# Slot assignment of the assignment one-hots in the MoE routing stage

A Trainium2 kernel in Tile, reviewed for correctness before it was run.

## The reference

~~~python
import jax, jax.numpy as jnp
from jax import lax
import numpy as np
D_MODEL = 1024
BATCH = 1
SEQ = 512
DEPTH = 2
HEAD_DIM = 64
A_HEADS = 8
A_KV_HEADS = 2
B_GROUPS = ((128, 1), (512, 4), (2048, 16))
B_HEADS_PER_GROUP = 4
B_HEADS = len(B_GROUPS) * B_HEADS_PER_GROUP
GRID_W = 64
ROPE_THETA = 10000.0
Q_BLOCK = 128
N_EXPERTS = 16
N_GROUPS = 4
EXPERTS_PER_GROUP = N_EXPERTS // N_GROUPS
TOP_K = 2
D_EXPERT = 256
LN_EPS = 1e-5
RMS_EPS = 1e-6
DN_ALPHA = (2.0 * DEPTH) ** 0.25
DN_BETA = (8.0 * DEPTH) ** -0.25
A_Q = A_HEADS * HEAD_DIM
A_KV = A_KV_HEADS * HEAD_DIM
B_W = B_HEADS * HEAD_DIM
B_OUT = B_HEADS_PER_GROUP * HEAD_DIM
N_IN = A_Q + 2 * A_KV + 3 * B_W + 2 * D_MODEL
IN_SPLITS = (A_Q, A_Q + A_KV, A_Q + 2 * A_KV, A_Q + 2 * A_KV + B_W,
             A_Q + 2 * A_KV + 2 * B_W, A_Q + 2 * A_KV + 3 * B_W)
kernel_name = "hybrid_gqa_dilated_moe_encoder"
def _layer_norm(x, g=None, b=None):
    xf = x.astype(jnp.float32)
    mu = jnp.mean(xf, -1, keepdims=True)
    var = jnp.mean(jnp.square(xf - mu), -1, keepdims=True)
    y = (xf - mu) * lax.rsqrt(var + LN_EPS)
    if g is not None:
        y = y * g.astype(jnp.float32) + b.astype(jnp.float32)
    return y.astype(x.dtype)
def _rms_norm(x, g):
    xf = x.astype(jnp.float32)
    y = xf * lax.rsqrt(jnp.mean(jnp.square(xf), -1, keepdims=True) + RMS_EPS)
    return (y * g.astype(jnp.float32)).astype(x.dtype)
def _axial_rope_tables(seq):
    rows = seq // GRID_W
    row = jnp.repeat(jnp.arange(rows), GRID_W).astype(jnp.float32)
    col = jnp.tile(jnp.arange(GRID_W), rows).astype(jnp.float32)
    axis_dim = HEAD_DIM // 2
    inv = ROPE_THETA ** (-jnp.arange(0, axis_dim, 2, dtype=jnp.float32) / axis_dim)
    ang = jnp.concatenate([row[:, None] * inv, col[:, None] * inv], -1)
    return jnp.cos(ang), jnp.sin(ang)
def _apply_rope(x, cos, sin):
    xf = x.astype(jnp.float32).reshape(x.shape[:-1] + (HEAD_DIM // 2, 2))
    x0, x1 = xf[..., 0], xf[..., 1]
    c = cos[None, :, None, :]
    s = sin[None, :, None, :]
    out = jnp.stack([x0 * c - x1 * s, x0 * s + x1 * c], -1).reshape(x.shape)
    return out.astype(x.dtype)
def _alibi_slopes(n):
    return jnp.exp2(-8.0 * jnp.arange(1, n + 1, dtype=jnp.float32) / n)
def _global_gqa(q, k, v):
    b, s = q.shape[0], q.shape[1]
    rep = A_HEADS // A_KV_HEADS
    nblk = s // Q_BLOCK
    scale = HEAD_DIM ** -0.5
    qb = q.reshape(b, nblk, Q_BLOCK, A_KV_HEADS, rep, HEAD_DIM).transpose(1, 0, 2, 3, 4, 5)
    def block(qi):
        sc = jnp.einsum('bqgrd,bkgd->bgrqk', qi, k).astype(jnp.float32) * scale
        p = jax.nn.softmax(sc, axis=-1)
        return jnp.einsum('bgrqk,bkgd->bqgrd', p.astype(v.dtype), v)
    o = lax.map(block, qb)
    return o.transpose(1, 0, 2, 3, 4, 5).reshape(b, s, A_Q)
def _dilated_group(q, k, v, window, dilation, slopes):
    b, s, h = q.shape[0], q.shape[1], q.shape[2]
    reach = window // (2 * dilation)
    offs = dilation * jnp.arange(-reach, reach + 1)
    nblk = s // Q_BLOCK
    scale = HEAD_DIM ** -0.5
    qb = q.reshape(b, nblk, Q_BLOCK, h, HEAD_DIM).transpose(1, 0, 2, 3, 4)
    starts = jnp.arange(nblk) * Q_BLOCK
    bias = -slopes[:, None] * jnp.abs(offs).astype(jnp.float32)[None, :]
    def block(args):
        qi, t0 = args
        pos = t0 + jnp.arange(Q_BLOCK)[:, None] + offs[None, :]
        valid = (pos >= 0) & (pos < s)
        idx = jnp.clip(pos, 0, s - 1)
        kg = jnp.take(k, idx, axis=1)
        vg = jnp.take(v, idx, axis=1)
        sc = jnp.einsum('bqhd,bqkhd->bhqk', qi, kg).astype(jnp.float32) * scale + bias[None, :, None, :]
        sc = jnp.where(valid[None, None], sc, -jnp.inf)
        lse = jax.nn.logsumexp(sc, axis=-1)
        p = jnp.exp(sc - lse[..., None])
        o = jnp.einsum('bhqk,bqkhd->bqhd', p.astype(v.dtype), vg)
        return o, lse.transpose(0, 2, 1)
    o, lse = lax.map(block, (qb, starts))
    o = o.transpose(1, 0, 2, 3, 4).reshape(b, s, h, HEAD_DIM)
    lse = lse.transpose(1, 0, 2, 3).reshape(b, s, h)
    return o, lse
def _mixer(h, w_in, qn_g, kn_g, w_pa, w_pb, w_o, cos, sin, slopes):
    b, s, _ = h.shape
    proj = h @ w_in
    qa, ka, va, qd, kd, vd, gates = jnp.split(proj, IN_SPLITS, axis=-1)
    qa = _apply_rope(_rms_norm(qa.reshape(b, s, A_HEADS, HEAD_DIM), qn_g), cos, sin)
    ka = _apply_rope(_rms_norm(ka.reshape(b, s, A_KV_HEADS, HEAD_DIM), kn_g), cos, sin)
    va = va.reshape(b, s, A_KV_HEADS, HEAD_DIM)
    out_a = _global_gqa(qa, ka, va)
    qd = qd.reshape(b, s, B_HEADS, HEAD_DIM)
    kd = kd.reshape(b, s, B_HEADS, HEAD_DIM)
    vd = vd.reshape(b, s, B_HEADS, HEAD_DIM)
    outs, lses = [], []
    for g, (window, dilation) in enumerate(B_GROUPS):
        sl = slice(g * B_HEADS_PER_GROUP, (g + 1) * B_HEADS_PER_GROUP)
        o, l = _dilated_group(qd[:, :, sl], kd[:, :, sl], vd[:, :, sl], window, dilation, slopes[sl])
        outs.append(o)
        lses.append(l)
    wts = jax.nn.softmax(jnp.stack(lses, 0), axis=0)
    out_b = jnp.sum(wts[..., None].astype(h.dtype) * jnp.stack(outs, 0), 0).reshape(b, s, B_OUT)
    g_a, g_b = jnp.split(jax.nn.sigmoid(gates), 2, axis=-1)
    merged = g_a * (out_a @ w_pa) + g_b * (out_b @ w_pb)
    return merged @ w_o
def _moe(h, w_router, router_bias, w_gate, w_up, w_down):
    b, s, d = h.shape
    t = h.reshape(b * s, d)
    scores = jax.nn.sigmoid((t @ w_router).astype(jnp.float32))
    sel = scores + router_bias.astype(jnp.float32)
    grp_score = jnp.sum(lax.top_k(sel.reshape(-1, N_GROUPS, EXPERTS_PER_GROUP), TOP_K)[0], -1)
    best = jnp.argmax(grp_score, axis=-1)
    in_group = (jnp.arange(N_EXPERTS) // EXPERTS_PER_GROUP)[None, :] == best[:, None]
    _, idx = lax.top_k(jnp.where(in_group, sel, -jnp.inf), TOP_K)
    top_s = jnp.take_along_axis(scores, idx, axis=-1)
    gate = top_s / jnp.sum(top_s, -1, keepdims=True)
    combine = jnp.sum(jax.nn.one_hot(idx, N_EXPERTS, dtype=jnp.float32) * gate[..., None], 1)
    hg = jnp.einsum('td,edf->tef', t, w_gate)
    hu = jnp.einsum('td,edf->tef', t, w_up)
    act = jax.nn.silu(hg) * hu * combine[..., None].astype(t.dtype)
    y = jnp.einsum('tef,efd->td', act, w_down)
    return y.reshape(b, s, d)
def setup_inputs(seed: int = 0) -> dict:
    key = jax.random.key(seed)
    ks = jax.random.split(key, 24)
    f32 = jnp.float32
    n = lambda k, shape, sc: jax.random.normal(k, shape, f32) * sc
    d = D_MODEL
    return {
        "x": n(ks[0], (BATCH, SEQ, d), 1.0),
        "c": n(ks[1], (BATCH, d), 1.0),
        "w_ada": n(ks[2], (DEPTH, d, 6 * d), 0.5 * d ** -0.5),
        "b_ada": n(ks[3], (DEPTH, 6 * d), 0.02),
        "w_in": n(ks[4], (DEPTH, d, N_IN), d ** -0.5),
        "q_norm_g": 1.0 + n(ks[5], (DEPTH, HEAD_DIM), 0.02),
        "k_norm_g": 1.0 + n(ks[6], (DEPTH, HEAD_DIM), 0.02),
        "w_branch_a": n(ks[7], (DEPTH, A_Q, d), A_Q ** -0.5),
        "w_branch_b": n(ks[8], (DEPTH, B_OUT, d), B_OUT ** -0.5),
        "w_out": n(ks[9], (DEPTH, d, d), DN_BETA * d ** -0.5),
        "ln1_g": 1.0 + n(ks[10], (DEPTH, d), 0.02),
        "ln1_b": n(ks[11], (DEPTH, d), 0.02),
        "w_router": n(ks[12], (d, N_EXPERTS), d ** -0.5),
        "router_bias": n(ks[13], (N_EXPERTS,), 0.01),
        "w_exp_gate": n(ks[14], (DEPTH, N_EXPERTS, d, D_EXPERT), d ** -0.5),
        "w_exp_up": n(ks[15], (DEPTH, N_EXPERTS, d, D_EXPERT), d ** -0.5),
        "w_exp_down": n(ks[16], (DEPTH, N_EXPERTS, D_EXPERT, d), DN_BETA * D_EXPERT ** -0.5),
        "ln2_g": 1.0 + n(ks[17], (DEPTH, d), 0.02),
        "ln2_b": n(ks[18], (DEPTH, d), 0.02),
    }
def reference(x, c, w_ada, b_ada, w_in, q_norm_g, k_norm_g, w_branch_a, w_branch_b, w_out,
              ln1_g, ln1_b, w_router, router_bias, w_exp_gate, w_exp_up, w_exp_down, ln2_g, ln2_b):
    s = x.shape[1]
    cos, sin = _axial_rope_tables(s)
    slopes = _alibi_slopes(B_HEADS)
    cond = jax.nn.silu(c)
    for l in range(DEPTH):
        mod = cond @ w_ada[l] + b_ada[l]
        sh1, sc1, g1, sh2, sc2, g2 = [m[:, None, :] for m in jnp.split(mod, 6, axis=-1)]
        h = _layer_norm(x) * (1.0 + sc1) + sh1
        mix = _mixer(h, w_in[l], q_norm_g[l], k_norm_g[l], w_branch_a[l], w_branch_b[l],
                     w_out[l], cos, sin, slopes)
        x = _layer_norm(DN_ALPHA * x + g1 * mix, ln1_g[l], ln1_b[l])
        h = _layer_norm(x) * (1.0 + sc2) + sh2
        ffn = _moe(h, w_router, router_bias, w_exp_gate[l], w_exp_up[l], w_exp_down[l])
        x = _layer_norm(DN_ALPHA * x + g2 * ffn, ln2_g[l], ln2_b[l])
    return x
_drawn_inputs = setup_inputs
def setup_inputs(seed=0):
    import zlib
    import numpy as np
    out = dict(_drawn_inputs(seed))
    spreads = {}
    factors = {'b_ada': 4.042, 'q_norm_g': 25.739, 'k_norm_g': 25.245, 'router_bias': 3.338}
    for name, (base, spread) in spreads.items():
        noise = np.random.default_rng([zlib.crc32(name.encode()), seed]).standard_normal(out[name].shape)
        drawn = base * np.exp(spread * noise) if base else spread * noise
        out[name] = __import__('jax').numpy.asarray(drawn.astype(out[name].dtype))
    for name, factor in factors.items():
        out[name] = (out[name] * factor).astype(out[name].dtype)
    return out
~~~

## The kernel before

This version deadlocked:

~~~text
DeadlockException: Deadlock detected!
Tile raw_5944 (needed by I-5945, InstDMACopy from kernel.py::159) is waiting for a slot of tag 'raw' (without tag= or offset=, a tile's tag is its name) of pool 'wp' (bufs=4); all of that tag's slots are held by raw_4826, raw_4828, raw_4830, raw_4832.
Tile rt_we_5402 (needed by I-5403, InstTensorTensor from kernel.py::1054) is waiting for a slot of tag 'rt_we' (without tag= or offset=, a tile's tag is its name) of pool 'sm' (bufs=1); all of that tag's slots are held by rt_we_5389.
Tile ow_4974 (needed by I-4963, BassTileConditionalBlock from kernel.py::1062) is waiting for a slot of tag 'sc' of pool 'sp' (bufs=5); only 1 of that tag's slots is held (by ats_4908), but this control-flow block can't start until as many are free as its body uses.
Tile raw8_5687 (needed by I-5688, InstDMACopy from kernel.py::159) is waiting for a slot of tag 'e8' of pool 'ep' (bufs=5); all of that tag's slots are held by raw8_4842, raw8_5087, raw8_5090, raw8_5092, raw8_5094.
If the tiles on a line above must be live at the same time, raise bufs= for their tag or give some of them another tag.
  line 1236, in kernel: with tile.TileContext(nc) as tc:
~~~

Parts that the change does not touch are left out, as marked.

~~~python
from contextlib import ExitStack
import numpy as np
import concourse.bass as bass
import concourse.tile as tile
from concourse import mybir
F32 = mybir.dt.float32
F32R = mybir.dt.float32r
BF16 = mybir.dt.bfloat16
I32 = mybir.dt.int32
AF = mybir.ActivationFunctionType
OP = mybir.AluOpType
X = mybir.AxisListType.X
PSUM = bass.MemoryType.PSUM
DRAM = bass.MemoryType.DRAM
P = 128
S = 512
D = 1024
NT = S // P
DEPTH = 2
HD = 64
NE = 16
NG = 4
CAP = 128
ALPHA = float((2.0 * DEPTH) ** 0.25)
LN_EPS = 1e-5
RMS_EPS = 1e-6
NEG = -1.0e30
_COLS = {}
def constants():
# ... lines 30 to 40 left out
    col = np.tile(np.arange(64), S // 64).astype(np.float32)
# ... lines 42 to 63 left out
    add("iota", np.tile(p, (P, 1)))
# ... lines 65 to 70 left out
def build(tc, A, out):
    nc = tc.nc
    with ExitStack() as es:
        pool = lambda **k: es.enter_context(tc.tile_pool(**k))
# ... lines 75 to 83 left out
        V, ACT, PE, PO, SY = nc.vector, nc.scalar, nc.tensor, nc.gpsimd, nc.sync
        def f4(name, shape, dt=F32):
            return fp.tile([P] + list(shape), dt, tag="f4", name=name)
        def e8(name, shape, dt=F32):
            return ep.tile([P] + list(shape), dt, tag="e8", name=name)
        def sc(name, shape, dt=F32, p=P):
            return sp.tile([p] + list(shape), dt, tag="sc", name=name)
        def small(name, shape, dt=F32, bufs=4, p=P):
            return sm.tile([p] + list(shape), dt, tag=name, name=name, bufs=bufs)
        def pmm(shape, name="mm"):
            return ps.tile(shape, F32, tag="mm", name=name, bufs=2)
        def ptp(shape, name="tp", dt=F32):
            return ps.tile(shape, dt, tag="tp", name=name, bufs=2)
        def pat(shape, name="at"):
            return ps.tile(shape, F32, tag="at", name=name, bufs=4)
        def tcols(t):
            return slice(t * P, (t + 1) * P)
        cond = cst.tile([P, 8], F32, name="cond")
# ... lines 102 to 112 left out
        for n in ("ident", "enc", "mhalf"):
            o, w = _COLS[n]
            t = cst.tile([P, w], F32, name="c_" + n)
# ... lines 116 to 118 left out
        one = cst.tile([P, 1], F32, name="one")
        V.memset(one, 1.0)
        identr = cst.tile([P, P], F32R, name="identr")
        V.tensor_copy(identr, ident)
        trib = cst.tile([P, P], BF16, name="trib")
        PO.dma_start(trib, csrc[:, _COLS["tri"][0]:_COLS["tri"][0] + P])
        oneb = cst.tile([P, P], BF16, name="oneb")
        V.memset(oneb, 1.0)
        selr = cst.tile([P, 2, P], F32R, name="selr")
# ... lines 128 to 131 left out
        iotab = cst.tile([P, P], BF16, name="iotab")
# ... lines 133 to 135 left out
        bcol = cst.tile([P, 96], F32, name="bcol")
# ... lines 137 to 139 left out
        wrt = cst.tile([P, 8, NE], F32, name="wrt")
        rbias = cst.tile([P, NE], F32, name="rbias")
        ACT.dma_start(rbias, A["router_bias"][None, :].to_broadcast([P, NE]))
        mcol = {(l, k): cst.tile([P, 8], F32, name=f"mc{l}_{k}") for l in range(DEPTH) for k in range(6)}
        moddr = {(l, k): dr.tile([1, D], F32, name=f"mod{l}_{k}") for l in range(DEPTH) for k in range(2, 6)}
        xdr = dr.tile([S, D], F32, name="xdr")
        issued = {}
        def wraw(src, shape, tag="raw", eng=SY, first=None):
            if tag in ("f4", "row"):
                n = 1024 // shape[1]
                raws = [(fp if tag == "f4" else rp).tile([P, n] + shape[1:], F32, tag=tag, name="raw4") for _ in range(shape[0] // n)]
# ... lines 151 to 155 left out
            raw = wp.tile([P] + shape, F32, tag="raw", name="raw", bufs=NRAW) if tag == "raw" else e8("raw8", shape)
# ... lines 157 to 160 left out
        def wsplit(src, shape, big=False, tag="raw", behind=()):
# ... lines 162 to 169 left out
            for i in range(a // h):
                s = slice(i * h, (i + 1) * h)
                if big:
                    H, L = Hb[:, s], Lb[:, s]
                else:
                    H = wp.tile([P, h] + shape[1:], F32R, tag="wH", name="wH", bufs=NWH)
                    L = wp.tile([P, h] + shape[1:], F32R, tag="wL", name="wL", bufs=NWH)
# ... lines 177 to 191 left out
        def row_load(src):
            r = rp.tile([P, D], F32, tag="row", name="row")
            ACT.dma_start(r, src.to_broadcast([P, D]))
            return r
        def ada_raw(l, c, h, m, tag="raw"):
            if tag == "e8":
                raw = e8("eraw", [m, 512])
            else:
                raw = wp.tile([P, m, 512], F32, tag="raw", name="araw", bufs=NRAW)
# ... lines 201 to 211 left out
        def ada_acc(l, c):
            acc = sp.tile([P, 512], F32, tag="acc", name="acc", bufs=2)
# ... lines 214 to 283 left out
        def head_first(xt):
# ... lines 285 to 294 left out
            for c in (2, 3, 0, 1):
                raw = ada_raw(0, c, 0, 4, tags.pop(0))
                part = ada_cols(lambda k: raw[:, k], lambda k: cond[:, k:k + 1], NPE)
                acc = sp.tile([P, 512], F32, tag="acc", name="acc", bufs=2)
# ... lines 299 to 312 left out
            W = w_block(0, 0)
# ... lines 314 to 320 left out
        def head_next(l):
            hH = [f4(f"hH{i}", [2, S], F32R) for i in range(4)]
            hL = [f4(f"hL{i}", [2, S], F32R) for i in range(4)]
            def tile_in(t, x, st):
                z = f4("hn", [D])
                plain(x, z, st)
                F = f4("hF", [8, P])
# ... lines 328 to 348 left out
        def layer(l, hH, hL, W0, after=None, qk=None):
# ... lines 350 to 378 left out
            for b in range(1, 3):
                W = wblk(256 * b)
# ... lines 381 to 411 left out
            def fill_b():
                for g in range(3):
                    qkb = e8("qkB", [4, S])
                    for which, lst in ((0, qB), (1, kB)):
                        W = wblk(768 + 768 * which + 256 * g)
# ... lines 417 to 427 left out
                    W = wblk(2304 + 256 * g)
# ... lines 429 to 455 left out
            def fill_g():
                for j in range(4):
                    dst = e8("gate", [4, S])
                    for b in range(2):
                        W = wblk(3072 + 512 * j + 256 * b)
# ... lines 461 to 476 left out
            QK, RS = {}, {}
# ... lines 478 to 524 left out
            PR, AV = {}, {}
# ... lines 526 to 541 left out
            def a_trans(h, t):
                key = h, t // 2
                if t % 2 == 0:
                    AV[key] = rp.tile([P, 4, 256], F32, tag="row", name="pT")
# ... lines 546 to 564 left out
            LAG = 2
# ... lines 566 to 577 left out
            for g, w in ((0, 1024), (1, 1024)):
                o = _COLS[f"bias{g}"][0]
                bt = rp.tile([P, w], F32, tag="row", name="biasB")
# ... lines 581 to 586 left out
            PB, OB = {}, {}
# ... lines 588 to 699 left out
            rows = [rp.tile([P, 2, S], F32, tag="row", name=f"st{i}")[0:4] for i in range(2)]
# ... lines 701 to 730 left out
            wrow = [rp.tile([P, 2, S], F32R, tag="row", name=f"wr{i}")[0:8] for i in range(2)]
# ... lines 732 to 735 left out
                    PE.transpose(p[0:8, tcols(t)], whl[:, g, t].rearrange("p a b -> p (a b)"), ident)
                ACT.copy(wrow[g], p[0:8, :])
            aH = [f4(f"aH{i}", [2, S], F32R) for i in range(2)]
            aL = [f4(f"aL{i}", [2, S], F32R) for i in range(2)]
            for i in range(2):
                ACT.copy(aH[i], aT[i])
                V.tensor_sub(aL[i], aT[i], aH[i].bitcast(F32))
            ACT.dma_start(wrt, A["w_router"].rearrange("(k p) e -> p k e", p=P))
            ones = sc("ones", [P])
            V.memset(ones, 1.0)
            wsh = sc("wsh", [8, NE])
            col = lambda k: mcol[l, k][:, :, None].to_broadcast([P, 8, NE])
            V.tensor_mul(wsh, wrt, col(3))
            V.tensor_mul(wrt, wrt, col(4))
            wk = sc("wk", [2, NE])
            for i, w in enumerate((wrt, wsh)):
                V.reduce_sum(wk[:, i], w.rearrange("p k e -> p e k"), axis=X)
            pr = ptp([P, 2, NE])
            PE.matmul(pr, lhsT=ones, rhs=wk, start=True, stop=True)
            rrow = small("rrow", [NE], bufs=1)
            V.tensor_copy(rrow, pr[:, 1])
            V.scalar_tensor_tensor(wrt, pr[:, 0:1].to_broadcast([P, 8, NE]), -1.0 / D, wrt, op0=OP.mult, op1=OP.add)
            gb1 = small("gb1", [2, 8], bufs=1)
            for i, n in enumerate(("ln1_g", "ln1_b")):
                ACT.dma_start(gb1[:, i], A[n][l].rearrange("(k p) -> p k", p=P))
            V.tensor_mul(wsh, wrt, gb1[:, 1, :, None].to_broadcast([P, 8, NE]))
            V.tensor_mul(wrt, wrt, gb1[:, 0, :, None].to_broadcast([P, 8, NE]))
            for i, w in enumerate((wrt, wsh)):
                V.reduce_sum(wk[:, i], w.rearrange("p k e -> p e k"), axis=X)
            pr = ptp([P, 2, NE])
            PE.matmul(pr, lhsT=ones, rhs=wk, start=True, stop=True)
            brow = small("brow", [NE], bufs=1)
            V.tensor_copy(brow, pr[:, 1])
            V.scalar_tensor_tensor(wrt, pr[:, 0:1].to_broadcast([P, 8, NE]), -1.0 / D, wrt, op0=OP.mult, op1=OP.add)
            step(fillg, 100)
            for j in (0, 2, 1, 3):
                for b in range(2):
                    with tc.issue_after(last.ins):
                        ACT.activation(gates[j][:, 2 * b:2 * b + 2], gates[j][:, 2 * b:2 * b + 2], AF.Sigmoid)
            wa = A["w_branch_a"][l]
            wb = A["w_branch_b"][l]
            bH = f4("bH", [2, S], F32R)
            bL = f4("bL", [2, S], F32R)
            def join():
                for i in range(2):
                    for g in range(3):
                        p = pat([P, S], "fb")
                        PE.matmul(p, lhsT=selr[0:8, i, :], rhs=wrow[g], start=True, stop=True)
                        V.tensor_mul(oB[g][:, i, :], oB[g][:, i, :], p)
                    V.tensor_add(oB[0][:, i, :], oB[0][:, i, :], oB[1][:, i, :])
                    V.tensor_add(oB[0][:, i, :], oB[0][:, i, :], oB[2][:, i, :])
                    ACT.copy(bH[:, i, :], oB[0][:, i, :])
                    V.tensor_sub(bL[:, i, :], oB[0][:, i, :], bH[:, i, :].bitcast(F32))
            for b in range(2):
                if b == 1:
                    join()
                WA = wsplit(wa[:, 512 * b:512 * b + 512].rearrange("(k p) n -> p k n", p=P), [4, 512])
                for c in range(4):
                    p = pmm([P, S], "pa")
                    gemm3(p, range(4), lambda k: WA(k, slice(c * P, (c + 1) * P)),
                          lambda k: (aH[k // 2][:, k % 2, :], aL[k // 2][:, k % 2, :]))
                    V.tensor_mul(gates[b][:, c, :], p, gates[b][:, c, :])
            mH = [f4(f"mH{i}", [2, S], F32R) for i in range(4)]
            mL = [f4(f"mL{i}", [2, S], F32R) for i in range(4)]
            for b in range(2):
                WB = wsplit(wb[:, 512 * b:512 * b + 512].rearrange("(k p) n -> p k n", p=P), [2, 512])
                for c in range(4):
                    ch = 4 * b + c
                    p = pmm([P, S], "pb")
                    gemm3(p, range(2), lambda k: WB(k, slice(c * P, (c + 1) * P)), lambda k: (bH[:, k, :], bL[:, k, :]))
                    ga, gb = gates[b][:, c, :], gates[2 + b][:, c, :]
                    V.tensor_mul(gb, p, gb)
                    V.tensor_add(ga, ga, gb)
                    Hm, Lm = mH[ch // 2][:, ch % 2, :], mL[ch // 2][:, ch % 2, :]
                    ACT.copy(Hm, ga)
                    V.tensor_sub(Lm, ga, Hm.bitcast(F32))
            r_g1 = row_load(moddr[l, 2])
            r_g = row_load(A["ln1_g"][l:l + 1, :])
            r_b = row_load(A["ln1_b"][l:l + 1, :])
            xr = []
            for t in range(NT):
                z = f4(f"xr{t}", [D])
                ACT.dma_start(z, (A["x"][0] if l == 0 else xdr)[tcols(t), :])
                ACT.mul(z, z, ALPHA)
                xr.append(z)
            WO = [wsplit(A["w_out"][l][:, 256 * b:256 * b + 256].rearrange("(k p) n -> p k n", p=P), [8, 256], big=(b >= 2))
                  for b in range(4)]
            r_sc2 = row_load(moddr[l, 4])
            r_sh2 = row_load(moddr[l, 3])
            lg = pat([P, NT, NE], "lg")
            rt = lambda n, shape: small("rt_" + n, shape, bufs=1)
            sco = rt("sco", [NT, NE])
            h2d = dr.tile([S, D], F32, name=f"h2d{l}")
            xsum = dr.tile([S, D], F32, name=f"xsum{l}")
            x1, r1 = [], []
            def out_block(t, b):
                cb = slice(256 * b, 256 * b + 256)
                p = (pat if b in OPAT else pmm)([P, 256], "mo")
                gemm3(p, range(8), lambda k: (mH[k // 2][:, k % 2, tcols(t)], mL[k // 2][:, k % 2, tcols(t)]),
                      lambda k: WO[b](k, slice(0, 256)))
                y = sc("mix", [256])
                V.tensor_mul(y, p, r_g1[:, cb])
                V.tensor_add(xr[t][:, cb], xr[t][:, cb], y)
            def tile_x1(t):
                for b in range(1, 4):
                    out_block(t, b)
                hT = f4("x1T", [8, P])
                for q in range(2):
                    p = ptp([P, 4, P])
                    transposes(lambda i: xr[t][:, (4 * q + i) * P:(4 * q + i + 1) * P], p, 4)
                    ACT.copy(hT[:, 4 * q:4 * q + 4, :], p)
                st = stats(xr[t])
                r1.append(st[1])
                n = norm(xr[t], "x1", r_g, r_b, st)
                x1.append(n)
                for k in range(8):
                    PE.matmul(lg[:, t, :], lhsT=hT[:, k, :], rhs=wrt[:, k, :], start=(k == 0), stop=(k == 7))
            def tile_h2(t):
                n = x1[t]
                st = stats(n)
                V.scalar_tensor_tensor(sco[:, t], lg[:, t], r1[t], brow, op0=OP.mult, op1=OP.add)
                V.scalar_tensor_tensor(sco[:, t], sco[:, t], st[1], rrow, op0=OP.mult, op1=OP.add)
                n2 = norm(n, "h2", r_sc2, r_sh2, st)
                (SY if t < NT - 1 else ACT).dma_start(h2d[tcols(t), :], n2)
                if t < NT - 1:
                    x_keep(t)
            def x_keep(t):
                ACT.mul(x1[t], x1[t], ALPHA)
                SY.dma_start(xsum[tcols(t), :], x1[t])
            for t in range(NT):
                out_block(t, 0)
            for t in range(NT):
                tile_x1(t)
                tile_h2(t)
            PRE = {}
            def x_src(e, w):
                if (e, w) in PRE:
                    return PRE.pop((e, w))
                return A["w_exp_" + w][l, e].rearrange("(k p) n -> p k n", p=P)
            x_shape = lambda w: [2, D] if w == "down" else [8, 256]
            order3 = [(e, w) for e in range(NE) for w in ("gate", "up", "down")]
            ahead = {(e, w) for e, w, _ in AHEADW}
            tags = {ew: WPAT[i % len(WPAT)] for i, ew in enumerate(ew for ew in order3 if ew not in ahead)}
            for e, w, tag in AHEADW[:HOLD]:
                PRE[e, w] = wraw(x_src(e, w), x_shape(w), tag)
            versus = sc("versus", [(NT + 1) * NG, 16])
            ACT.mul(versus.rearrange("p a b -> p (a b)"), r_sc2[:, 0:(NT + 1) * NG * 16], 0.0)
            sig = ACT.activation(sco, sco, AF.Sigmoid)
            xes = [f4("xe", [D]) for _ in range(NXE)]
            with tc.issue_after(sig.ins):
                x_keep(NT - 1)
                for z in xes:
                    ACT.mul(z, r_sc2, 0.0)
            sel = rt("sel", [NT, NE])
            V.tensor_add(sel, sco, rbias[:, None, :].to_broadcast([P, NT, NE]))
            NTG = NT * NG
            g4 = lambda z: z.rearrange("p t (g e) -> p (t g) e", g=NG)
            te = lambda z: z.rearrange("p (t g) e -> p t (g e)", t=NT)
            def ranks(v, c, dst):
                for d in range(1, 4):
                    a, b = v[:, :, 0:4 - d], v[:, :, d:4]
                    w = 5 * (3 - d) + 1
                    V.tensor_tensor(c[:, :, 4 * d:4 * d + w:5], a, b, op=OP.is_ge)
                    V.tensor_tensor(c[:, :, d:d + w:5], b, a, op=OP.is_gt)
                V.reduce_sum(dst, c.rearrange("p n (i j) -> p n i j", i=4), axis=X)
            fl = lambda z: z.rearrange("p t g -> p (t g)")
            duo = rt("duo", [NTG, 6])
            v4s, at = g4(sel), 0
            for d in range(1, 4):
                V.tensor_add(duo[:, :, at:at + 4 - d], v4s[:, :, 0:4 - d], v4s[:, :, d:4])
                at += 4 - d
            gs = rt("gs", [NT, NG])
            V.tensor_reduce(fl(gs), duo, axis=X, op=OP.max)
            gr = rt("gr", [NT, NG])
            ranks(gs, versus[:, NTG:], gr)
            rank = rt("rank", [NTG, 4])
            ranks(g4(sel), versus[:, 0:NTG], rank)
            V.scalar_tensor_tensor(rank, fl(gr)[:, :, None].to_broadcast([P, NTG, 4]), 8.0, rank, op0=OP.mult, op1=OP.add)
            asgb = small("asgb", [NT, NE], BF16, bufs=1)
            V.tensor_scalar(asgb, te(rank), 2.0, None, op0=OP.is_lt)
            o12 = rt("o12", [2, NT, NE])
            for k in range(2):
                V.tensor_scalar(o12[:, k], te(rank), float(k), None, op0=OP.is_equal)
            pos = pat([P, NT + 1, NE], "pos")
            for t in range(NT):
                for u in range(t):
                    PE.matmul(pos[:, t, :], lhsT=oneb, rhs=asgb[:, u, :], start=(u == 0), stop=False)
                PE.matmul(pos[:, t, :], lhsT=trib, rhs=asgb[:, t, :], start=(t == 0), stop=True)
            for u in range(NT):
                PE.matmul(pos[:, NT, :], lhsT=oneb, rhs=asgb[:, u, :], start=(u == 0), stop=(u == NT - 1))
            src = sc("src", [2 * NT, 2, NE], BF16)
            enc = ct["enc"].rearrange("p (t i) -> p t i", i=2)
            for k in range(2):
                V.tensor_mul(src[:, NT * k:NT * k + NT], o12[:, k][:, :, None, :].to_broadcast([P, NT, 2, NE]),
                             enc[:, :, :, None].to_broadcast([P, NT, 2, NE]))
            tmp = rt("tmp", [2, NT, NE])
            sv = rt("sv", [2, 2, NT])
            V.tensor_mul(tmp, o12, pos[:, None, 0:NT, :].to_broadcast([P, 2, NT, NE]))
            V.reduce_sum(sv[:, 0], tmp, axis=X)
            mp = pat([P, NE], "mp")
            ats = sc("ats", [2 * NT, P], BF16)
            for k in range(2):
                for t in range(NT):
                    at = ats[:, NT * k + t]
                    V.tensor_scalar(at, iotab, sv[:, 0, k, t:t + 1], None, op0=OP.is_equal)
                    for i in range(2):
                        last = PE.matmul(mp, lhsT=at, rhs=src[:, NT * k + t, i], start=(k == 0 and t == 0 and i == 0),
                                         stop=(k == 1 and t == NT - 1 and i == 1))
            with tc.issue_after(last.ins):
                idle = pat([P, 512], "idle")
                for i in range(NIDLE):
                    warm = PE.matmul(idle, lhsT=oneb, rhs=ats[:, 0:4], start=(i == 0), stop=(i == NIDLE - 1))
            cnti = small("cnti", [1], I32, bufs=1)
            V.tensor_reduce(cnti, pos[:, NT, :], axis=X, op=OP.max)
            tidx = small("tidx", [NE], I32, bufs=1)
            order1 = V.tensor_scalar(tidx, mp, -1.0, float(S), op0=OP.mult, op1=OP.add)
            gsl, posf = rt("gsl", [NE]), rt("posf", [NT + 1, NE])
            def token_weights():
                V.tensor_mul(tmp, o12, sco[:, None].to_broadcast([P, 2, NT, NE]))
                V.reduce_sum(sv[:, 1], tmp, axis=X)
                den = rt("den", [NT])
                V.tensor_add(den, sv[:, 1, 0, :], sv[:, 1, 1, :])
                V.reciprocal(den, den)
                V.tensor_mul(tmp, tmp, den[:, None, :, None].to_broadcast([P, 2, NT, NE]))
            def slot_weights():
                gp = pat([P, NE], "gp")
                atf = f4("atf", [2 * NT, P])
                ACT.copy(atf, ats)
                for n in range(2 * NT):
                    PE.matmul(gp, lhsT=atf[:, n], rhs=tmp[:, n // NT, n % NT], start=(n == 0), stop=(n == 2 * NT - 1))
                V.tensor_copy(posf, pos)
                V.tensor_copy(gsl, gp)
            r_g2 = row_load(moddr[l, 5])
            YE = []
            XE, XS, WD = {}, {}, {}
            def x_load(e):
                xe = xes[e % len(xes)]
                XE[e] = xe
                return PO.indirect_dma_start(
                    out=xe, out_offset=None, in_=h2d,
                    in_offset=bass.IndirectOffsetOnAxis(ap=tidx[:, e:e + 1], axis=0),
                    bounds_check=S - 1, oob_is_err=False)
            def x_split(e):
                xe = XE.pop(e)
                xH = f4("xH", [8, P], F32R)
                xL = f4("xL", [8, P], F32R)
                for q in range(2):
                    p = ptp([P, 4, P])
                    transposes(lambda i: xe[:, (4 * q + i) * P:(4 * q + i + 1) * P], p, 4)
                    i = split_ps(p, xH[:, 4 * q:4 * q + 4, :], xL[:, 4 * q:4 * q + 4, :])
                XS[e] = xH, xL
                return i
            def x_prod(e, w):
                xH, xL = XS[e]
                W = wsplit(x_src(e, w), x_shape(w), tag=tags.get((e, w)), behind=[order1] if (e, w) in BEHIND else [])
                p = pmm([P, 256])
                gemm3(p, range(8), lambda k: (xH[:, k, :], xL[:, k, :]), lambda k: W(k, slice(0, 256)))
                return p
            def x_gate(e):
                p = x_prod(e, "gate")
                a = sc("ea", [256])
                ACT.activation(a, p, AF.Silu)
                WD[e] = a
            def x_up(e):
                a = WD[e]
                p = x_prod(e, "up")
                XS.pop(e)
                V.scalar_tensor_tensor(a, a, gsl[:, e:e + 1], p, op0=OP.mult, op1=OP.mult)
                raw = x_src(e, "down")
                if not callable(raw):
                    raw = wraw(raw, x_shape("down"), tags[e, "down"])
                W = {}
                for j in range(2):
                    for k in range(2):
                        w = raw(slice(k, k + 1))[:, :, 512 * j:512 * j + 512]
                        if (k, j) in DS:
                            w = wsplit(lambda s: w, [1, 512], behind=[order1] if e < 2 else [])
                            W[k, j] = w(0, slice(0, 512))
                        else:
                            W[k, j] = w[:, 0]
                WD[e] = a, W
            def x_down(e):
                a, W = WD.pop(e)
                p = ptp([P, 2, P])
                transposes(lambda i: a[:, i * P:(i + 1) * P], p, 2)
                eT = sc("eT", [2, P])
                ACT.copy(eT, p)
                eH = sc("eH", [2, P], F32R)
                eL = sc("eL", [2, P], F32R)
                split_ps(p, eH, eL)
                keep = e >= NE - NKEEP
                ye = rp.tile([P, D], F32, tag="row", name="yk") if keep else f4("ye", [D])
                for j in range(2):
                    js = slice(512 * j, 512 * j + 512)
                    p = pmm([P, 512])
                    todo = []
                    for k in range(2):
                        if isinstance(W[k, j], tuple):
                            H, L = W[k, j]
                            todo += [(eH[:, k], H), (eH[:, k], L), (eL[:, k], H)]
                        else:
                            todo.append((eT[:, k], W[k, j]))
                    for i, (a, w) in enumerate(todo):
                        PE.matmul(p, lhsT=a, rhs=w, start=(i == 0), stop=(i == len(todo) - 1))
                    V.tensor_mul(ye[:, js], p, r_g2[:, js])
                if keep:
                    YE.append(ye)
                    return
                PO.indirect_dma_start(
                    out=xsum, out_offset=bass.IndirectOffsetOnAxis(ap=tidx[:, e:e + 1], axis=0),
                    in_=ye, in_offset=None, bounds_check=S - 1, oob_is_err=False, compute_op=OP.add)
            G = f4("G", [NKEEP, NT, P])
            def keep_weights():
                for i in range(NKEEP):
                    e = NE - NKEEP + i
                    a = sc("ae", [NT, P])
                    p = ptp([P, NT, P])
                    we = rt("we", [NT])
                    V.tensor_add(we, o12[:, 0, :, e], o12[:, 1, :, e])
                    for t in range(NT):
                        V.tensor_scalar(a[:, t], iotab, posf[:, t, e:e + 1], we[:, t:t + 1], op0=OP.is_equal, op1=OP.mult)
                        PE.transpose(p[:, t], a[:, t], ident)
                    ACT.copy(G[:, i], p)
            def overflow():
                rv = nc.values_load(cnti[0:1, 0:1], min_val=0, max_val=S,
                                    skip_runtime_bounds_check_because="a count of tokens")
                with tc.If(rv > CAP):
                    token_weights()
                    row = rt("row", [2, NT])
                    V.tensor_scalar(row, sv[:, 0], float(CAP), None, op0=OP.is_ge)
                    code = rt("code", [NT])
                    V.tensor_add(code, enc[:, :, 0], enc[:, :, 1])
                    ow = sc("ow", [2, NT, NE])
                    V.tensor_mul(ow, tmp, row[:, :, :, None].to_broadcast([P, 2, NT, NE]))
                    V.tensor_mul(row, row, code[:, None].to_broadcast([P, 2, NT]))
                    oc = sc("oc", [2, NT, NE])
                    V.tensor_mul(oc, o12, row[:, :, :, None].to_broadcast([P, 2, NT, NE]))
                    V.tensor_add(oc[:, 0], oc[:, 0], oc[:, 1])
                    oi = sc("oi", [NE * NT], I32)
                    V.tensor_scalar(oi.rearrange("p (e t) -> p t e", t=NT), oc[:, 0], -1.0, float(S), op0=OP.mult, op1=OP.add)
                    og = sc("og", [NE * NT])
                    V.tensor_add(og.rearrange("p (e t) -> p t e", t=NT), ow[:, 0], ow[:, 1])
                    sh = sc("sh", [NE * NT], I32)
                    sg = rt("sg", [NE * NT])
                    with tc.For_i(0, NE, 1) as e:
                        def blocks(w, tags, view):
                            r = []
                            for i, tag in enumerate(tags):
                                z = wp.tile([P, 512], F32, tag=tag, name="f" + w, bufs=NWH)
                                ACT.dma_start(*view(z, A["w_exp_" + w][l][bass.ds(e, 1)], i))
                                r.append(z)
                            return r
                        pair = lambda z, a, i: (z.rearrange("p (k n) -> p k n", k=2),
                                                a[:, 256 * i:256 * i + 256].rearrange("o (k p) n -> p (o k) n", p=P))
                        fg = blocks("gate", ["wH"] * 4, pair)
                        fu = blocks("up", ["wL"] * 4, pair)
                        fd = [f4(f"fd{k}", [D]) for k in range(2)]
                        for k in range(2):
                            ACT.dma_start(fd[k], A["w_exp_down"][l][bass.ds(e, 1)][0, P * k:P * k + P])
                        with tc.For_i(0, S, P) as t:
                            xe = f4("fx", [D])
                            ACT.dma_start(xe, h2d[bass.ds(t, P), :])
                            xT = f4("fxT", [8, P])
                            for q in range(2):
                                p = ptp([P, 4, P])
                                transposes(lambda i: xe[:, (4 * q + i) * P:(4 * q + i + 1) * P], p, 4)
                                V.tensor_copy(xT[:, 4 * q:4 * q + 4, :], p)
                            pg = pmm([P, 256])
                            pu = pmm([P, 256])
                            for q, w in ((pg, fg), (pu, fu)):
                                for k in range(8):
                                    PE.matmul(q, lhsT=xT[:, k, :], rhs=w[k // 2][:, 256 * (k % 2):256 * (k % 2) + 256], start=(k == 0), stop=(k == 7))
                            a = sc("fa", [256])
                            ACT.activation(a, pg, AF.Silu)
                            V.tensor_mul(a, a, pu)
                            p = ptp([P, 2, P])
                            transposes(lambda i: a[:, i * P:(i + 1) * P], p, 2)
                            aT2 = sc("fa2", [2, P])
                            V.tensor_copy(aT2, p)
                            fy = rp.tile([P, D], F32, tag="row", name="fy")
                            for j in range(2):
                                js = slice(512 * j, 512 * j + 512)
                                py = pmm([P, 512])
                                for k in range(2):
                                    PE.matmul(py, lhsT=aT2[:, k, :], rhs=fd[k][:, js], start=(k == 0), stop=(k == 1))
                                V.scalar_tensor_tensor(fy[:, js], py, og[:, 0:1], r_g2[:, js], op0=OP.mult, op1=OP.mult)
                            PO.indirect_dma_start(
                                out=xsum, out_offset=bass.IndirectOffsetOnAxis(ap=oi[:, 0:1], axis=0),
                                in_=fy, in_offset=None, bounds_check=S - 1, oob_is_err=False, compute_op=OP.add)
                            n = NE * NT - 1
                            V.tensor_copy(sh[:, 0:n], oi[:, 1:])
                            V.tensor_copy(oi[:, 0:n], sh[:, 0:n])
                            V.tensor_copy(sg[:, 0:n], og[:, 1:])
                            V.tensor_copy(og[:, 0:n], sg[:, 0:n])
            for e in range(AHEAD):
                x_load(e)
            def load_held():
                hold = None
                for e, w, tag in AHEADW[HOLD:]:
                    with ExitStack() as order:
                        if hold is not None:
# ... lines 1137 to 1163 left out
            Y, XO = {}, {}
# ... lines 1165 to 1201 left out
NXE = 3
BEHIND = ((0, "gate"), (0, "up"))
HOLD = 7
NIDLE = 7
DS = ((0, 1), (1, 1))
WPAT = ("e8",) * 5 + ("raw",) * 4
NE8 = 5
NROW = 5
EKEEP = 2
OPAT = (1, 3)
NKEEP = 2
NRAW = 4
AHEADW = ((0, "gate", "raw"), (0, "up", "raw"), (0, "down", "raw"), (1, "gate", "raw"), (1, "up", "f4"), (1, "down", "f4"),
          (2, "gate", "e8"), (2, "up", "e8"), (2, "down", "e8"), (3, "gate", "e8"), (3, "up", "e8"), (3, "down", "row"))
RLAG = 1
AHEAD = 2
NPE = 3
ADA = ((4, 5, 8, 9, 6, 7, 10, 11, 14, 15, 12, 13, 16, 17), (8, 9, 6, 7, 10, 11))
NWH = 6
_INS = ["x", "c", "w_ada", "b_ada", "w_in", "q_norm_g", "k_norm_g", "w_branch_a", "w_branch_b", "w_out",
        "ln1_g", "ln1_b", "w_router", "router_bias", "w_exp_gate", "w_exp_up", "w_exp_down", "ln2_g", "ln2_b"]
def kernel(**inputs):
# ... lines 1224 to 1227 left out
    for name in _INS:
        a = np.ascontiguousarray(inputs[name])
        arrays[f"in_{name}"] = a
        A[name] = nc.dram_tensor(f"in_{name}", a.shape, mybir.dt.from_np(a.dtype), kind="ExternalInput").ap()
    a = constants()
    arrays["in_consts"] = a
    A["consts"] = nc.dram_tensor("in_consts", a.shape, F32, kind="ExternalInput").ap()
    out = nc.dram_tensor("out_0", (1, S, D), F32, kind="ExternalOutput").ap()
# ... lines 1236 to 1240 left out
~~~

## The change

The routing stage builds one-hot rows `ats` that map tokens to expert slots. They are used for the token index table, for the idle warm-up matmuls, and later for the per-slot gate weights. The change takes `ats` from the five-slot scratch tag `sc` and puts it under the larger `f4` tag. This leaves the scratch tag free for the conditional overflow block, which needs it whole, while `ats` stays alive until `slot_weights` has copied it.

~~~diff
--- before.py
+++ after.py
@@ -932,9 +932,9 @@
             sv = rt("sv", [2, 2, NT])
             V.tensor_mul(tmp, o12, pos[:, None, 0:NT, :].to_broadcast([P, 2, NT, NE]))
             V.reduce_sum(sv[:, 0], tmp, axis=X)
             mp = pat([P, NE], "mp")
-            ats = sc("ats", [2 * NT, P], BF16)
+            ats = f4("ats", [2 * NT, P], BF16)
             for k in range(2):
                 for t in range(NT):
                     at = ats[:, NT * k + t]
                     V.tensor_scalar(at, iotab, sv[:, 0, k, t:t + 1], None, op0=OP.is_equal)
~~~

## The check

The check is the build for the chip, then a run in the instruction-level simulator with its race detector on. The run must end, and the outputs must be finite and agree with the reference within bounds. The ways it can end:

A. it passes
B. a data race: two accesses to the same memory (SBUF, PSUM or DRAM) that nothing orders, a PSUM bank conflict among them
C. a semaphore race: a wait that different increments can meet, or an increment or clear that is not ordered with a wait and can change what the wait sees
D. deadlock or hang: instructions wait on each other for ever, whether the build finds the cycle, the simulator stops, or the run times out
E. NaN or inf turns up in an output or on the way
F. wrong values: finite, but they differ from the reference by more than the check allows
G. a read of memory that was never written or still holds another tile's data, or an access out of bounds
H. the build refuses the kernel: no space, an operand or instruction that the hardware rules do not allow, or a check of the builder such as low-precision accumulation
I. the chip stops the program with an error

## The review, before the run

**Why the old build stuck.** `ats_4908` was held until `ACT.copy(atf, ats)` in `slot_weights`. The ids place the `If` (I-4963) about 55 after `ats_4908`. The visible steps up to `x_load` and `values_load` fill that gap, so `slot_weights` is traced after `overflow()`.

`atf` is an `f4` tile, and so are `fd0`, `fd1`, `fx` and `fxT` inside the block. Tiles of one tag are first written in code order, so `atf` had to wait for the block. The block in turn waited for the `sc` slot of `ats`, which closes the cycle.

The other report lines fit as consequences. `rt_we` waits on an earlier `we` whose readers need `posf` and an `ae` tile behind the block. The `raw` and `e8` slots hold expert weights: the splits of gate and up need `wH` and `wL` tiles behind the block's, and the products that read down directly need, through the gate and up products, `xH`, an `f4` tile behind the block.

**`sc` after the change.** The report says only `ats` held a slot, so now none is held. In the body, `ow`, `oc`, `oi` and `og` are live together, which is 4. Once `ow` and `oc` are dead, `oi`, `og`, `sh`, `fa` and `fa2` make 5. That equals `bufs=5`.

**`f4` after the change (least trusted, because `bufs` of `fp` is not shown).**
- Held when the block wants to start: `(1,"up")` takes two tiles (n = 4 of 8) and `(1,"down")` takes two (n = 1 of 2). `xes` takes 3 and `ats` takes 1, for a sum of 8.
- The block adds `fd` ×2, `fx` and `fxT`, for a sum of 12.
- A lower bound on the pool comes from the output stage. `mH` 4, `mL` 4, `xr` 4, `x1T` and `x1` are live together, so the pool has at least about 14 slots. The block fits.
- `G` takes its slot only at its first write in `keep_weights`, which needs `posf`, so it is not held here.
- Up to the `atf` copy, with the block's tiles released: 8 held, `xH`/`xL` for up to two experts (4), and `atf` (1), for a sum of 13. Even if one had to wait, the first pair is released by expert 0's matmuls. Those do not need `atf`; only the later `scalar_tensor_tensor` needs `gsl`.

**New `f4` position of `ats`.** It now follows `xes` in the tag's order. The `xes` are written by `ACT.mul(z, r_sc2, 0.0)` after the sigmoid, and none of that depends on `ats`. `x_load` needs `tidx`, which follows `ats`, but it writes tiles that already have slots. No back edge appears.

**Other resources of the block.** It needs 4 `wH` and 4 `wL` of 6, two `mm`, up to two `tp` and one `row`. The `WO` splits and routing matmuls before it can finish. Later users of those tags stand behind it in tag order. `pos` stays in an `at` bank through the block, but the body uses no `at` tile.

**Space and shape.** `[8,128]` BF16 is 2 KiB per partition, and an `f4` slot is at least 4 KiB (`[D]` F32). The `sc` slot stays at least 2 KiB because `ae` is `[4,128]` F32. SBUF use does not grow. `ats[:, 0:4]` is still 512 columns, one PSUM bank of fp32.

**Ordering of data.** All eight slices of `ats` are written by `V.tensor_scalar(at, iotab, ...)` before the idle matmuls and the copy. Its readers are the `mp` matmuls, the idle matmuls and the copy. Tile releases the slot after all of them, so a later `xH` or `ye` cannot overwrite it early.

**`tmp` and `sv`.** `token_weights` rewrites `tmp` from `o12` and `sco`, so running it in the block and again outside gives the same result. It writes `sv[:, 1]` and leaves the positions in `sv[:, 0]` alone.

**DRAM.** `xsum` and `h2d` are Tile DRAM tiles. Their conflicting writes, gathers and accumulating scatters keep their traced order, and the change does not touch them.

**Numerics.** The one-hots are exact in BF16 and the dtype is unchanged. No value differs from what the `sc` tile would have held.

**Left open.** The calls in the hidden lines after `load_held`, and layer 1, which the earlier build may never have reached in scheduling. Layer 1 runs the same code with the same counts.

Chances: A 0.77, B 0.03, C 0.01, D 0.11, E 0.01, F 0.03, G 0.02, H 0.02, I 0.00.

Forecast: A.

## The result

The version passed the check.

## Why

**The slot cycle is cut at its one visible link.** In code order `ats` is first written in the routing stage, before `overflow()` is defined or called. `ow` comes later, as the first `sc` tile in the body of `with tc.If(rv > CAP):`. In the failed build the later block waited for `sc` slots, and the earlier `ats_4908` held one. The report says the block "can't start until as many are free as its body uses".

The body's need follows from the two builds: four free slots did not suffice, and five did. The body writes seven `sc` tiles. Taking `oi`, `og`, `sh`, `fa` and `fa2` as all held through the inner loop gives five. In code order, though, `fa` is last read before `fa2` is first written, and `sh` is first written after both, so fewer are live at once. How the builder counts is not shown. With `bufs=5` and `ats` in the tag only four were free. After the change none is held by `ats`.

**Why `ats` had not been released.** Its last reader is `ACT.copy(atf, ats)` in `slot_weights`. The call is in lines left out. The gap from 4908 to I-4963 is too short to hold the routing steps, `x_load` and `slot_weights` as well, so that call most likely follows the block.

Then `atf`, an `f4` tile, stands in tag order behind the body's `fd0`, `fd1`, `fx` and `fxT`. The holder's last reader waited for the block, and the block for the holder. The other three lines of the report can be read as followers, and all four were gone once one allocation moved.

**`f4` carries the new tile.** Around the block, four held weight tiles, three `xes` and `ats` make 8. The body adds 4, for 12. The `bufs` of `fp` is not shown, but `mH`, `mL`, `xr` and `x1T` need 13 slots together at the output stage. The build then went through, which settles the fit over both layers.

In tag order `ats` comes after `xes`, which are written by `ACT.mul(z, r_sc2, 0.0)` with no need of `ats`. No wait runs backward.

**Data.** Each slice of `ats` is written by `V.tensor_scalar(at, iotab, ...)`. It is read by the `mp` matmuls, the idle matmuls and the copy, and Tile orders these and releases the slot after the last. `[8, 128]` BF16 is 2 KiB, inside an `f4` slot of at least 4 KiB. Dtype and values are unchanged.

**Slips that would have broken it (not run).** Had another `sc` tile been held across the block in place of `ats`, the count would again be 4 against 5. Had `f4` had fewer free slots than the block uses, the same kind of deadlock could have moved there; a pool of 11 would already have stuck at the output stage, which needs 13. A smaller tag whose slots the block needs whole would do likewise.

**Not settled.** Nothing shown says whether the `If` was taken, so the pass may say nothing of the values its body computes. The exact order of the hidden calls, the `bufs` of `fp`, and whether `bufs=6` for `sp` would also have worked are open.

## On a chip

The pass is a simulator result, and nothing shown ran on a chip. By the Trainium skill's "DMA: Bandwidth & Descriptors", another DMA's write that lands between an accumulating DMA's read and its write of the same bytes is lost, and a destination index repeated in one scatter keeps only one addend, so on a chip the scatters into `xsum` rest on the semaphore waits that Tile inserts and on the in-bounds token indices being distinct within each scatter.

## The review in hindsight

The forecast was right. The deciding step was to set the block's need of five `sc` slots against "bufs=5" and the one slot held by `ats`, and then to repeat the count for `f4`, the tag that took the tile over.

Two steps were looser than they read. The `sc` counts of four and five are not tiles live together in code order: `oc` is last read before `og` is first written, and `fa` before `fa2`. The number five is borne out by the two builds, not by that count.

The bound "at least about 14 slots" counts `x1` as an `f4` tile, but `x1` comes from `norm`, whose tag is in lines left out. The visible lines give 13 (`mH` 4, `mL` 4, `xr` 4, `x1T` 1). That still covers the 12 at the block and just equals the 13 counted up to the `atf` copy, so the conclusion stands with less margin than stated.

The review rightly inferred the place of `slot_weights` from the tile numbers, and it marked the hidden calls as open. It did not say that the run may never enter the overflow block, which limits what the pass says about the body.

## What to carry to other kernels

When a conditional block shares a tag with tiles around it, count the slots of that tag its body may use, without trusting a count of tiles live at once in code order, and compare it with `bufs` less every slot held by a tile that the body does not use and whose last reader comes after the block. When a long-lived tile moves to another tag, make the same count for the new tag, and check that no earlier first write in that tag depends on the moved tile. A report with several waiting tags may need only one link cut, so look for the holder whose last reader stands behind its waiter.
